# A change to a kernel

A Trainium2 kernel in Tile. Each change is traced through the code before it is run; then its result is given, and at the end why.

## The inputs

From the reference program:

~~~python
D_MODEL = 1024
BATCH = 1
SEQ = 1024
DEPTH = 2
HEAD_DIM = 64
ROPE_THETA = 10000.0
Q_BLOCK = 128
NORM_EPS = 1e-6
NEG_INF = -1e30
BIG = 1e30
NSA_HEADS = 8
NSA_GROUPS = 2
NSA_HPG = NSA_HEADS // NSA_GROUPS
CMP_BLOCK = 32
CMP_STRIDE = 16
SEL_BLOCK = 64
SEL_TOPK = 16
WINDOW = 512
NSA_Q_CHUNK = 64
DIFF_HEADS = 4
DIFF_VDIM = 2 * HEAD_DIM
SB_HEADS = D_MODEL // HEAD_DIM
SB_WIDTH = SB_HEADS * HEAD_DIM
FFN_HIDDEN = -(-(8 * D_MODEL) // (3 * 256)) * 256
NSA_Q_W = NSA_HEADS * HEAD_DIM
NSA_KV_W = NSA_GROUPS * HEAD_DIM
NSA_GATE_W = 3 * NSA_HEADS
DIFF_QK_W = DIFF_HEADS * 2 * HEAD_DIM
DIFF_V_W = DIFF_HEADS * DIFF_VDIM
EVEN_SIZES = (NSA_Q_W, NSA_KV_W, NSA_KV_W, NSA_KV_W, NSA_KV_W, NSA_KV_W, NSA_KV_W,
              NSA_GATE_W, DIFF_QK_W, DIFF_QK_W, DIFF_V_W)
EVEN_IN = sum(EVEN_SIZES)
EVEN_OUT = NSA_HEADS * HEAD_DIM + DIFF_HEADS * DIFF_VDIM
N_EVEN = (DEPTH + 1) // 2
N_ODD = DEPTH // 2
kernel_name = "nsa_diff_stickbreaking_hybrid"
def setup_inputs(seed: int = 0) -> dict:
    key = jax.random.key(seed)
    ks = jax.random.split(key, 24)
    d = D_MODEL
    return {
        "x": _nrm(ks[0], (BATCH, SEQ, d), 1.0),
        "norm_mix": 1.0 + _nrm(ks[1], (DEPTH, d), 0.02),
        "norm_ffn": 1.0 + _nrm(ks[2], (DEPTH, d), 0.02),
        "norm_final": 1.0 + _nrm(ks[3], (d,), 0.02),
        "even_w_in": _nrm(ks[4], (N_EVEN, d, EVEN_IN), d ** -0.5),
        "even_w_out": _nrm(ks[5], (N_EVEN, EVEN_OUT, d), EVEN_OUT ** -0.5),
        "cmp_pos_k": _nrm(ks[6], (N_EVEN, CMP_BLOCK, HEAD_DIM), 0.3),
        "cmp_w_k": _nrm(ks[7], (N_EVEN, CMP_BLOCK * HEAD_DIM, HEAD_DIM), (CMP_BLOCK * HEAD_DIM) ** -0.5),
        "cmp_pos_v": _nrm(ks[8], (N_EVEN, CMP_BLOCK, HEAD_DIM), 0.3),
        "cmp_w_v": _nrm(ks[9], (N_EVEN, CMP_BLOCK * HEAD_DIM, HEAD_DIM), (CMP_BLOCK * HEAD_DIM) ** -0.5),
        "diff_lq1": _nrm(ks[10], (N_EVEN, HEAD_DIM), 0.1),
        "diff_lk1": _nrm(ks[11], (N_EVEN, HEAD_DIM), 0.1),
        "diff_lq2": _nrm(ks[12], (N_EVEN, HEAD_DIM), 0.1),
        "diff_lk2": _nrm(ks[13], (N_EVEN, HEAD_DIM), 0.1),
        "diff_subln": 1.0 + _nrm(ks[14], (N_EVEN, DIFF_VDIM), 0.02),
        "odd_w_in": _nrm(ks[15], (N_ODD, d, 3 * SB_WIDTH), d ** -0.5),
        "odd_w_out": _nrm(ks[16], (N_ODD, SB_WIDTH, d), SB_WIDTH ** -0.5),
        "ffn_w_gate": _nrm(ks[17], (DEPTH, d, FFN_HIDDEN), d ** -0.5),
        "ffn_w_up": _nrm(ks[18], (DEPTH, d, FFN_HIDDEN), d ** -0.5),
        "ffn_w_down": _nrm(ks[19], (DEPTH, FFN_HIDDEN, d), FFN_HIDDEN ** -0.5),
    }
def setup_inputs(seed=0):
    import zlib
    import numpy as np
    out = dict(_drawn_inputs(seed))
    spreads = {}
    factors = {'norm_ffn': 3.044,
     'norm_final': 3.002,
     'cmp_pos_k': 8.0,
     'diff_lq1': 8.0,
     'diff_subln': 4.751}
    for name, (base, spread) in spreads.items():
        noise = np.random.default_rng([zlib.crc32(name.encode()), seed]).standard_normal(out[name].shape)
        drawn = base * np.exp(spread * noise) if base else spread * noise
        out[name] = __import__('jax').numpy.asarray(drawn.astype(out[name].dtype))
    for name, factor in factors.items():
        out[name] = (out[name] * factor).astype(out[name].dtype)
    return out
~~~

## The kernel

This version passes the check below. Parts that the changes do not touch are left out, as marked.

~~~python
import math
from contextlib import ExitStack
import numpy as np
import concourse.bass as bass
import concourse.tile as tile
from concourse import mybir
from concourse.masks import make_identity
from concourse._compat import with_exitstack
F32 = mybir.dt.float32
F32R = mybir.dt.float32r
BF16 = mybir.dt.bfloat16
AF = mybir.ActivationFunctionType
ALU = mybir.AluOpType
AX = mybir.AxisListType
PSUM = bass.MemoryType.PSUM
DRAM = bass.MemoryType.DRAM
S = 1024
D = 1024
NT = S // 128
KT = D // 128
FH = 2816
HT = FH // 128
KE = 6
NE = 1024
EPS = 1e-6
NEG = -1e30
PAIRED = (0, 4, 1, 5, 2, 6, 3, 7)
LAM_INIT = 0.8 - 0.6 * math.exp(-0.3 * 0)
SCALE = 64 ** -0.5
# ... lines 30 to 32 left out
def trunk(ctx: ExitStack, tc: tile.TileContext, x, norm_mix, norm_ffn, norm_final,
# ... lines 34 to 39 left out
    cp = ctx.enter_context(tc.tile_pool(name="cp", bufs=1))
    hp = ctx.enter_context(tc.tile_pool(name="hp", bufs=1))
    wp = ctx.enter_context(tc.tile_pool(name="wp", bufs=3))
    ps = ctx.enter_context(tc.tile_pool(name="ps", bufs=2, space=PSUM))
    dp = ctx.enter_context(tc.tile_pool(name="dp", bufs=1, space=DRAM))
    def pool(name, bufs):
        return tc.tile_pool(name=name, bufs=bufs, reuse_waits="tile")
    def ps_s(name):
        return ps.tile([128, 2, 512], F32, name=name, tag="s", bufs=2)
    def ps_t(name):
        return ps.tile([128, 512], F32, name=name, tag="t", bufs=3)
    def ps_o(name):
        return ps.tile([128, 512], F32, name=name, tag="o", bufs=1)
    def ps_pj(name):
        return ps.tile([128, 512], F32, name=name, tag="t", bufs=3)
    def ps_s0(name):
        return ps_s(name)[:, 0, :]
    lone = (ps_s0, ps_o, ps_s0)
    ident = cp.tile([128, 128], F32, name="ident")
    make_identity(nc, ident)
    ident_r = cp.tile([128, 128], F32R, name="ident_r")
    nc.vector.tensor_copy(ident_r, ident)
    ident_b = cp.tile([128, 128], BF16, name="ident_b")
    nc.vector.tensor_copy(ident_b, ident)
    zero = cp.tile([128, 128], F32, name="zero")
    nc.vector.memset(zero, 0.0)
    def mask_tile(name, pattern, base, cmul, op, shape):
        m = cp.tile(shape, BF16, name=name)
        nc.gpsimd.memset(m, 0.0)
        nc.gpsimd.affine_select(m, m, pattern=pattern, compare_op=op, fill=NEG,
                                base=base, channel_multiplier=cmul)
        return m
# ... lines 72 to 74 left out
    def load_w(src, row0, nkt, segs, name, lo_eng=None, wpool=None):
        n = sum(w for _, w in segs)
        kpu = min(nkt, 1024 // n)
        units = []
        for k0 in range(0, nkt, kpu):
            kn = min(kpu, nkt - k0)
            raw = wp.tile([128, 1024], F32, name=f"{name}r{k0}", tag="raw", bufs=3)
            rv = raw[:, :kn * n].rearrange("p (k n) -> p k n", n=n)
            c = 0
            for off, w in segs:
                nc.sync.dma_start(
                    rv[:, :, c:c + w],
                    src[row0 + k0 * 128:row0 + (k0 + kn) * 128, off:off + w]
                    .rearrange("(k p) n -> p k n", p=128))
                c += w
            hi = (wpool or wp).tile([128, 1024], F32R, name=f"{name}h{k0}", tag="whi")
            lo = (wpool or wp).tile([128, 1024], F32R, name=f"{name}l{k0}", tag="wlo")
            nc.gpsimd.tensor_scalar(hi[:, :kn * n], raw[:, :kn * n], 1.0, 1.0,
                                    op0=ALU.mult, op1=ALU.mult)
            (lo_eng or nc.vector).tensor_tensor(lo[:, :kn * n], raw[:, :kn * n],
                                    hi[:, :kn * n].bitcast(F32), op=ALU.subtract)
            units.append((hi, lo))
        def at(kt):
            hi, lo = units[kt // kpu]
            j = (kt % kpu) * n
            return hi[:, j:j + n], lo[:, j:j + n]
        return at
    def mm3(o, a, b, start, stop, onto=False):
        nc.tensor.matmul(o, a[0], b[0], start=start, stop=False, skip_group_check=onto)
        nc.tensor.matmul(o, a[0], b[1], start=False, stop=False, skip_group_check=onto)
        nc.tensor.matmul(o, a[1], b[0], start=False, stop=stop, skip_group_check=onto)
    def unit8(name, b, f, hl):
        return hp.tile([128, 4, 512], F32R, name=name, tag=f"h{b}{f}{hl}")
    def new_hf(name, f):
        return tuple([unit8(f"{name}{hl}{f}{b}", b, f, hl) for b in range(2)] for hl in "hl")
    def new_h(name):
        return [new_hf(name, f) for f in range(2)]
    def h_tok(h, kt, tt):
        hi, lo = h[tt // 4]
        c = (tt % 4) * 128
        return hi[kt // 4][:, kt % 4, c:c + 128], lo[kt // 4][:, kt % 4, c:c + 128]
    def h_half(h, kt, f):
        return h[f][0][kt // 4][:, kt % 4, :], h[f][1][kt // 4][:, kt % 4, :]
    def alt(pf, i):
        return pf[i % len(pf)] if pf else None
    def proj_tok(h, tt, w, n, name, p=None):
        o = ps_pj(name) if p is None else p(name)
        for kt in range(KT):
            mm3(o[:, :n], h_tok(h, kt, tt), w(kt), kt == 0, kt == KT - 1)
        return o
    zc = cp.tile([128, 1], F32, name="zc")
    nc.vector.memset(zc, 0.0)
    mhalf = cp.tile([128, 1], F32, name="mhalf")
    nc.vector.memset(mhalf, -0.5)
    def rstd_of(sp, ss, n, name):
        v = sp.tile([128, 1], F32, name=f"{name}v", tag="rsv", bufs=4)
        nc.vector.tensor_scalar(v, ss, 1.0 / n, EPS, op0=ALU.mult, op1=ALU.add)
        r = sp.tile([128, 1], F32, name=f"{name}r", tag="rsr", bufs=4)
        nc.gpsimd.tensor_tensor(r, v, mhalf, op=ALU.pow)
        return r
    def load_gain(sp, row, name, tag="gain", bufs=1):
        g = sp.tile([128, D], F32, name=name, tag=tag, bufs=bufs)
        nc.sync.dma_start(g, row.partition_broadcast(128))
        return g
    def norm_tile(sp, xt, gain, name, tag="ny", bufs=2):
        y = sp.tile([128, D], F32, name=f"{name}y", tag=tag, bufs=bufs)
        ss = sp.tile([128, 1], F32, name=f"{name}ss", tag="nss", bufs=4)
        nc.scalar.activation(y, xt, AF.Square, accum_out=ss)
        r = rstd_of(sp, ss, D, name)
        nc.vector.scalar_tensor_tensor(y, xt, r, gain, op0=ALU.mult, op1=ALU.mult)
        return y
    def put_h(h, y, tt, name):
        for b in range(2):
            t = ps_t(f"{name}t{b}")
            tv = t.rearrange("p (k c) -> p k c", c=128)
            for k in range(4):
                nc.tensor.transpose(tv[:, k, :], y[:, (b * 4 + k) * 128:(b * 4 + k + 1) * 128], ident)
            hi, lo = h[tt // 4]
            c = (tt % 4) * 128
            hs = hi[b][:, :, c:c + 128]
            nc.scalar.copy(hs, tv)
            nc.vector.tensor_tensor(lo[b][:, :, c:c + 128], tv, hs.bitcast(F32), op=ALU.subtract)
# ... lines 157 to 173 left out
    def like(p, sv, c0, nk):
        v = p[:, c0:c0 + nk]
        return v if len(sv.shape) == 2 else v.rearrange("p (b n) -> p b n", b=2)
    def softmax(sm, sv, pv, name, clamp=False):
        nmx = sm.tile([128, 1], F32, name=f"{name}m", tag="nmx", bufs=8)
# ... lines 179 to 182 left out
        rs = sm.tile([128, 1], F32, name=f"{name}s", tag="rs", bufs=8)
# ... lines 184 to 186 left out
        r = sm.tile([128, 1], F32, name=f"{name}r", tag="rr", bufs=8)
        nc.vector.reciprocal(r, rs)
        return rs, r
    def run_segments(segs):
        pend = []
        def push(u):
            pend.append(u)
            for st in range(4):
                for d in range(min(len(pend), 6)):
                    v = pend[-1 - d]
                    if v and v[st] and v[4][st] == d:
                        v[st]()
        for units, fills, n, skip, *spread in segs:
            work = list(fills)
            taken = 0
            def step():
                while work:
                    try:
                        next(work[0])
                        return True
                    except StopIteration:
                        work.pop(0)
                return False
            for i, u in enumerate(units):
                push(u)
                want = -(-(spread or [n])[0] * (i + 1 - skip) // max(1, len(units) - skip))
# ... lines 213 to 218 left out
    oT_d = dp.tile([KT, 128, S], F32, name="oT_d")
    x1_d = dp.tile([S, D], F32, name="x1_d")
    def even_attention(op):
# ... lines 222 to 226 left out
        sub = ap.tile([128, 128], F32, name="sub", bufs=1)
        nlam = ap.tile([128, 1], F32, name="nlam", bufs=1)
        h = new_h("ha")
        with pool("na", 2) as np_:
            for tt in range(NT):
                xt = np_.tile([128, D], F32, name=f"xa{tt}", tag="xa", bufs=3)
# ... lines 233 to 237 left out
        rope = a0.tile([128, NT, 160], F32, name="rope", bufs=1)
        nc.sync.dma_start(rope, rope_tab.rearrange("(t p) c -> p t c", p=128))
        gates = a0.tile([128, NT, 24], F32, name="gates", bufs=1)
        m_cmp = a0.tile([128, NT, 128], BF16, name="m_cmp", bufs=1)
        nc.gpsimd.memset(m_cmp, 0.0)
        nc.gpsimd.affine_select(m_cmp, m_cmp, pattern=[[128, NT], [-16, 128]],
                                compare_op=ALU.is_ge, fill=NEG, base=-31, channel_multiplier=1)
        w_in = even_w_in[0]
        def rope_on(src, n, tt, dst, name, scaled=False):
            nh = n // 64
            t1 = a0.tile([128, 256], F32, name=f"{name}t1", tag="rt1", bufs=1)
            t2 = a0.tile([128, 256], F32, name=f"{name}t2", tag="rt2", bufs=1)
# ... lines 250 to 258 left out
            nc.vector.tensor_tensor(
                t2[:, :n].rearrange("p (h t d) -> p h t d", t=2, d=32),
                src.rearrange("p (h t d) -> p h t d", t=2, d=32)[:, :, ::-1, :],
                ssn.rearrange("p h (t d) -> p h t d", t=2), op=ALU.mult)
            nc.gpsimd.tensor_tensor(dst, t1[:, :n], t2[:, :n], op=ALU.add)
        def q_chunk(c0, name, done, pf=None):
            w = load_w(w_in, 0, KT, [(c0, 256)], name, nc.gpsimd)
            q = ap.tile([128, NT, 256], F32, name=f"{name}qn", tag="qn", bufs=2)
            done(q)
            for tt in range(NT):
                o = proj_tok(h, tt, w, 256, f"{name}o{tt}", alt(pf, tt))
                rope_on(o[:, :256], 256, tt, q[:, tt, :], f"{name}_{tt}", True)
                yield
        def kv_chunk(segs, name, split_v, done, pf=None):
            w = load_w(w_in, 0, KT, segs, name, nc.gpsimd)
            ks = [ak.tile([128, S], F32R, name=f"{name}k{i}", tag="K", bufs=4) for i in range(2)]
            if split_v:
                vs = [av.tile([128, NT, 128], F32R, name=f"{name}v{i}", tag="V", bufs=4) for i in range(2)]
            else:
                vs = av.tile([128, NT, 128], F32, name=f"{name}v", tag="V", bufs=4)
            done((ks, vs))
            khls = []
            def k_stack(tt):
                t = ps_t(f"{name}kt{tt}").bitcast(F32R)
                for i in range(2):
                    nc.tensor.transpose(t[:, i * 128:(i + 1) * 128],
                                        khls[tt][:, i].rearrange("p a d -> p (a d)"), ident_r)
                for i in range(2):
                    nc.scalar.copy(ks[i][:, tt * 128:(tt + 1) * 128], t[:, i * 128:(i + 1) * 128].bitcast(F32))
            for tt in range(NT):
                o = proj_tok(h, tt, w, 256, f"{name}o{tt}", alt(pf, tt))
                kr = a0.tile([128, 128], F32, name=f"{name}kr{tt}", tag="kr")
                rope_on(o[:, :128], 128, tt, kr, f"{name}_{tt}")
                khl = a0.tile([128, 2, 2, 64], F32R, name=f"{name}khl{tt}", tag="khl", bufs=3)
# ... lines 293 to 310 left out
        kcst = a0.tile([128, 2, 192], F32R, name="kcst", bufs=1)
        vcst = a0.tile([128, 2, 128], F32R, name="vcst", bufs=1)
# ... lines 313 to 315 left out
        def compress():
            with pool("cm", 1) as cm:
                wk = cm.tile([128, 16, 64], F32, name="wk")
                wv = cm.tile([128, 16, 64], F32, name="wv")
                nc.sync.dma_start(wk, cmp_w_k[0].rearrange("(j p) c -> p j c", p=128))
                nc.sync.dma_start(wv, cmp_w_v[0].rearrange("(j p) c -> p j c", p=128))
                pos = cm.tile([16, 2, 128], F32, name="pos")
                nc.sync.dma_start(pos[:, 0, :], cmp_pos_k[0].rearrange("(j o) d -> j (o d)", o=2))
                nc.sync.dma_start(pos[:, 1, :], cmp_pos_v[0].rearrange("(j o) d -> j (o d)", o=2))
                posT = cm.tile([128, 2, 16], F32, name="posT")
# ... lines 326 to 330 left out
                nat = ap.tile([128, NT, 256], F32, name="cnat", tag="qn", bufs=2)
# ... lines 332 to 336 left out
                lam4 = cm.tile([128, 4, 64], F32, name="lam4", bufs=1)
                for i, a in enumerate((diff_lq1, diff_lk1, diff_lq2, diff_lk2)):
                    nc.sync.dma_start(lam4[:, i, :], a[0].partition_broadcast(128))
                lamp = cm.tile([128, 2, 64], F32, name="lamp", bufs=1)
                nc.vector.tensor_tensor(lamp, lam4[:, 0::2, :], lam4[:, 1::2, :], op=ALU.mult)
                lam2 = cm.tile([128, 2], F32, name="lam2", bufs=1)
# ... lines 343 to 348 left out
                for i, wc in enumerate((wk, wv)):
                    a2 = cm.tile([128, 2, S], F32, name=f"a2{i}", tag="a2")
# ... lines 351 to 360 left out
                    xx = cm.tile([128, 16, 2, 64], F32, name=f"xx{i}")
# ... lines 362 to 376 left out
                    else:
                        vt = cm.tile([64, 128], F32, name="vcT")
# ... lines 379 to 385 left out
        def q_stack(q, qb, p, name):
# ... lines 387 to 389 left out
            qh = ap.tile([128, 2, 2, 64], F32R, name=f"{name}qh", tag="qh", bufs=2)
            ql = ap.tile([128, 2, 2, 64], F32R, name=f"{name}ql", tag="ql", bufs=2)
# ... lines 392 to 398 left out
            st = ap.tile([128, 2, 2, 128], F32R, name=f"{name}qs", tag="qs", bufs=2)
            nc.scalar.copy(st, t.bitcast(F32).rearrange("p (i j c) -> p i j c", i=2, j=2))
            return [(st[:, i, 0, :], st[:, i, 1, :]) for i in range(2)]
        def pv2(o, ptiles, blocks, first, last, name):
            ap = at_
            n = len(blocks)
            for b in range(0, n, 2):
# ... lines 406 to 412 left out
                ph = ap.tile([128, 512], F32R, name=f"{name}ph{b}", tag="pth", bufs=3)
                pl = ap.tile([128, 512], F32R, name=f"{name}pl{b}", tag="ptl", bufs=3)
# ... lines 415 to 421 left out
        def nsa_units(g, q, ks, vs, kw, vw):
            ap = at_
            def unit(qb, p, box, sel):
# ... lines 425 to 429 left out
                def s0():
                    if not sel:
                        box["qs"] = q_stack(q(), qb, p, nm)
                def s1():
                    qs = box["qs"]
                    kst = (ks if sel else kw)()
                    for i in range(2):
# ... lines 437 to 448 left out
                        pt = ap.tile([128, S], F32, name=f"{nm}p{i}", tag="P", bufs=6)
# ... lines 450 to 458 left out
                def s2():
# ... lines 460 to 466 left out
                    if sel:
                        tmp = ap.tile([64, 256], F32, name=f"{nm}ot", tag="otmp", bufs=1)
                        nc.scalar.copy(tmp, o[64:128, :])
                        os_ = ap.tile([128, 128], F32, name=f"{nm}os", tag="ost", bufs=2)
# ... lines 471 to 482 left out
        def diff_units(hd, q, k, v):
            ap = at_
            def unit(qb):
# ... lines 486 to 488 left out
                def s0():
                    box["qs"] = q_stack(q(), qb, hd % 2, nm)
                def s1():
                    qs = box["qs"]
                    pts, sums, recs = [], [], []
                    for m in range(2):
# ... lines 495 to 498 left out
                        pt = ap.tile([128, S], F32, name=f"{nm}p{m}", tag="P", bufs=6)
# ... lines 500 to 503 left out
                    c2 = sm.tile([128, 1], F32, name=f"{nm}c2", tag="c2")
# ... lines 505 to 508 left out
                def s2():
                    p0, vv = box["p"], v()
                    o = ps_o(f"{nm}o")[:, :128]
                    for b in range(0, qb + 1, 4):
# ... lines 513 to 517 left out
                        pt = ap.tile([128, 512], F32, name=f"{nm}pT{b}", tag="pth", bufs=3)
# ... lines 519 to 522 left out
                    on = ap.tile([128, 128], F32, name=f"{nm}on", tag="on")
                    nc.scalar.copy(on, o)
                    ss = sm.tile([128, 1], F32, name=f"{nm}ss", tag="dss")
                    sq = ap.tile([128, 128], F32, name=f"{nm}sq", tag="dsq")
                    nc.scalar.activation(sq, on, AF.Square, scale=box["r"], accum_out=ss)
                    rst = rstd_of(sm, ss, 128, nm)
                    c1 = sm.tile([128, 1], F32, name=f"{nm}c1", tag="c1")
# ... lines 530 to 532 left out
                def s3():
                    t = ps_t(f"{nm}ot")
                    nc.tensor.transpose(t[:, :128], box["on"], ident)
                    if hd == 3:
                        op.put_last(t[:, :128], slice(0, 128), qb * 128, 128)
                        return
                    os_ = ap.tile([128, 128], F32, name=f"{nm}os", tag="ost", bufs=2)
                    nc.scalar.copy(os_, t[:, :128])
                    nc.sync.dma_start(oT_d[4 + hd, :, qb * 128:(qb + 1) * 128], os_)
# ... lines 542 to 546 left out
        def fill_q(key, c0, pf=None):
            return q_chunk(c0, key, lambda v: st.__setitem__(key, v), pf)
        def fill_kv(key, segs, split_v, pf=None):
            return kv_chunk(segs, key, split_v, lambda v: st.__setitem__(key, v), pf)
        def fill_d(hd):
            return fill_kv(f"dk{hd}", [(DK0 + hd * 128, 128), (DV0 + hd * 128, 128)], False)
        def nsa(g):
            return nsa_units(g, lambda: st[f"q{g}"], lambda: st["ks"][0][g], lambda: st["ks"][1][g],
                             lambda: st["kw"][0][g], lambda: st["kw"][1][g])
        def diff(hd):
            return diff_units(hd, lambda: st[f"dq{hd // 2 * 2}"], lambda: st[f"dk{hd}"][0],
                              lambda: st[f"dk{hd}"][1])
        xr = []
        def stage(j):
            if not xr:
                xr.append(ap.tile([128, NT, 256], F32, name="xr", tag="qn", bufs=2))
            return xr[0][:, j % NT, :]
        early = op.early(fill_d(3), 4, stage)
        run_segments([
            ([], [fill_kv("ks", [(KS0, 256)], True, lone), fill_kv("kw", [(KW0, 256)], True, lone),
# ... lines 567 to 574 left out
    class OutProj:
        def __init__(self, o_dram, w_src, res, part, name):
            self.o, self.w, self.res, self.part, self.name, self.h = o_dram, w_src, res, part, name, [None, None]
        def half(self, f):
            if self.h[f] is None:
                self.h[f] = new_hf(self.name, f)
            return self.h[f]
        def put_last(self, src, pr, c0, n):
            hi, lo = self.half(c0 // 512)
            c = c0 % 512
            hs = hi[1][pr, 3, c:c + n]
            nc.scalar.copy(hs, src)
            nc.vector.tensor_tensor(lo[1][pr, 3, c:c + n], src, hs.bitcast(F32), op=ALU.subtract)
        def load(self, f, k0, kn):
            hi, lo = self.half(f)
            for k in range(k0, k0 + kn, 2):
                n = min(2, k0 + kn - k)
                raw = wp.tile([128, 2, 512], F32, name=f"{self.name}r{f}{k}", tag="raw", bufs=3)[:, :n, :]
                nc.sync.dma_start(raw, self.o[k:k + n, :, f * 512:(f + 1) * 512].rearrange("k p c -> p k c"))
                hs = hi[k // 4][:, k % 4:k % 4 + n, :]
                nc.gpsimd.tensor_scalar(hs, raw, 1.0, 1.0, op0=ALU.mult, op1=ALU.mult)
                nc.vector.tensor_tensor(lo[k // 4][:, k % 4:k % 4 + n, :], raw, hs.bitcast(F32),
                                        op=ALU.subtract)
        def early(self, chunk, n0, stage):
            for _ in range(n0):
                next(chunk)
                yield
            name = self.name
            pieces = [(0, k) for k in range(0, KE, 2)]
            for _ in chunk:
                if pieces:
                    f, k = pieces.pop(0)
                    self.load(f, k, min(2, KE - k))
                yield
            for f, k in pieces:
                self.load(f, k, min(2, KE - k))
            pieces = [(1, k) for k in range(0, KE, 2)]
            for c in range(NE // 256):
                w = load_w(self.w, 0, KE, [(c * 256, 256)], f"{name}w{c}")
                for tt in range(NT):
                    if pieces:
                        f, k = pieces.pop(0)
                        self.load(f, k, min(2, KE - k))
                    rows, cols = slice(tt * 128, (tt + 1) * 128), slice(c * 256, (c + 1) * 256)
                    xr = stage(c * NT + tt)
                    nc.sync.dma_start(xr, self.res[rows, cols])
                    o = ps_pj(f"{name}o{c}{tt}")
                    for kt in range(KE):
                        mm3(o[:, :256], h_tok(self.h, kt, tt), w(kt), kt == 0, kt == KE - 1)
                    nc.vector.tensor_tensor(xr, o[:, :256], xr, op=ALU.add)
                    nc.sync.dma_start(self.part[rows, cols], xr)
                    yield
        def rest(self):
            for f in range(2):
                self.load(f, KE, KT - 1 - KE)
                yield
        def late(self, xs):
            h, name = self.h, self.name
            for tt in PAIRED:
                rows = slice(tt * 128, (tt + 1) * 128)
                if NE < D:
                    nc.sync.dma_start(xs[tt][:, NE:], self.res[rows, NE:])
                nc.sync.dma_start(xs[tt][:, :NE], self.part[rows, :NE])
            if NE < D:
                w0 = load_w(self.w, 0, KT, [(NE, D - NE)], f"{name}w3")
            ws = [load_w(self.w, KE * 128, KT - KE, [(c * 512, min(512, NE - c * 512))], f"{name}x{c}")
                  for c in range(2)]
            for tt in PAIRED:
                if NE < D:
                    o = proj_tok(h, tt, w0, D - NE, f"{name}p{tt}", ps_pj)
                    xv = xs[tt][:, NE:]
                    nc.vector.tensor_tensor(xv, o[:, :D - NE], xv, op=ALU.add)
                s = ps_s(f"{name}q{tt}")
                for b in range(2):
                    n = min(512, NE - b * 512)
                    for kt in range(KE, KT):
                        mm3(s[:, b, :n], h_tok(h, kt, tt), ws[b](kt - KE), kt == KE, kt == KT - 1)
                    xv = xs[tt][:, b * 512:b * 512 + n]
                    nc.vector.tensor_tensor(xv, s[:, b, :n], xv, op=ALU.add)
    xm_d = dp.tile([S, D], F32, name="xm_d")
    t_d = [dp.tile([4, 128, HT // 2, 512], F32, name=f"t_d{i}") for i in range(2)]
    GROUPS = ((0, 6), (6, HT // 2))
    LEFT = ("a11", "a12", "a22", "s1", "s2", "s3", "s4")
    act_d = {(k, g): dp.tile([4, 128, k1 - k0, 128], F32, name=f"act_d{k}{g}")
             for k in LEFT for g, (k0, k1) in enumerate(GROUPS)}
    def round_to(eng, dst, src):
        if eng is nc.scalar:
            nc.scalar.copy(dst, src)
        else:
            eng.tensor_scalar(dst, src, 1.0, 1.0, op0=ALU.mult, op1=ALU.mult)
    def rest_of(eng, dst, src, hi):
        eng.tensor_tensor(dst, src, hi.bitcast(F32), op=ALU.subtract)
    def ffn(layer, op, name, last):
        with pool(f"{name}fq", 1) as fq:
            h = {}
            def block(key, f=None, b=None):
                h[key] = [unit8(f"{name}{key}{hl}", b, f, hl) if f is not None else
                          fq.tile([128, 4, 512], F32R, name=f"{name}{key}{hl}", tag=f"q{key}{hl}") for hl in "hl"]
# ... lines 673 to 679 left out
            with pool(f"{name}fx", 1) as fx:
                ffn_prep(layer, op, name, fx, h)
            with pool(f"{name}fp", 2) as fp:
                for p in range(HT // 2):
                    gate_up(layer, p, name, fp, h)
                down(layer, name, fq, fp, last)
    def ffn_prep(layer, op, name, fx, h):
        xs = {tt: fx.tile([128, D], F32, name=f"{name}x{tt}") for tt in PAIRED}
        op.late(xs)
        gain = load_gain(fx, norm_ffn[layer], f"{name}g")
        for j in range(4):
            c = slice(j * 128, (j + 1) * 128)
            tv = {}
            for i, tt in enumerate((j, j + 4)):
                nc.sync.dma_start(xm_d[tt * 128:(tt + 1) * 128, :], xs[tt])
                y = norm_tile(fx, xs[tt], gain, f"{name}n{tt}")
                for b in range(2):
                    t = (ps_o if i and b else ps_t)(f"{name}p{tt}{b}")
                    tv[b, i] = t.rearrange("p (k c) -> p k c", c=128)
                    for k in range(4):
                        nc.tensor.transpose(tv[b, i][:, k, :], y[:, (b * 4 + k) * 128:(b * 4 + k + 1) * 128], ident)
            def split(key, src, hi_eng, lo_eng):
                hi, lo = (v[:, :, c] for v in h[key])
                round_to(hi_eng, hi, src)
                rest_of(lo_eng, lo, src, hi)
            split("b11", tv[0, 0], nc.scalar, nc.vector)
            split("b21", tv[1, 0], nc.scalar, nc.vector)
            b12 = fx.tile([128, 4, 128], F32, name=f"{name}b12{j}", tag="b12", bufs=2)
            nc.scalar.copy(b12, tv[0, 1])
            ts = {k: fx.tile([128, 4, 128], F32, name=f"{name}{k}{j}", tag=k, bufs=2) for k in ("t1", "t2", "t3", "t4")}
            nc.vector.tensor_tensor(ts["t1"], b12, tv[0, 0], op=ALU.subtract)
            nc.vector.tensor_tensor(ts["t2"], tv[1, 1], ts["t1"], op=ALU.subtract)
            nc.vector.tensor_tensor(ts["t3"], tv[1, 1], b12, op=ALU.subtract)
            nc.vector.tensor_tensor(ts["t4"], tv[1, 0], ts["t2"], op=ALU.subtract)
            split("b22", tv[1, 1], nc.scalar, nc.vector)
            for k in ("t2", "t3", "t1", "t4"):
                split(k, ts[k], nc.scalar, nc.vector if j == 3 else nc.gpsimd)
    def gate_up(layer, p, name, fp, h):
        def weights(src, nm):
            raw = []
            for b in range(2):
                r = wp.tile([128, 1024], F32, name=f"{nm}r{b}", tag="raw", bufs=3).rearrange("p (k n) -> p k n", n=256)
                nc.sync.dma_start(r, src[b * 512:(b + 1) * 512, p * 256:(p + 1) * 256].rearrange("(k p) n -> p k n", p=128))
                raw.append(r)
            a11, a21, a12, a22 = (raw[b][:, :, i * 128:(i + 1) * 128] for b in range(2) for i in range(2))
            w = {}
            hl = fp.tile([128, 2, 4, 128], F32R, name=f"{nm}a", tag="wa", bufs=2)
            hl = [hl[:, i] for i in range(2)]
            round_to(nc.scalar, hl[0], a11)
            rest_of(nc.vector, hl[1], a11, hl[0])
            w["a11"] = [(hl[0][:, k, :], hl[1][:, k, :]) for k in range(4)]
            def two(keys, src, wpool, tag, hi_eng, bufs):
                hi, lo = (wpool.tile([128, 1024], F32R, name=f"{nm}{keys[0]}{x}", tag=tag + t, bufs=bufs)
                          .rearrange("p (k n) -> p k n", n=256) for x, t in (("h", "hi"), ("l", "lo")))
                round_to(hi_eng, hi, src)
                rest_of(nc.vector, lo, src, hi)
                for i, key in enumerate(keys):
                    cs = slice(i * 128, (i + 1) * 128)
                    w[key] = [(hi[:, k, cs], lo[:, k, cs]) for k in range(4)]
            two(("a12", "a22"), raw[1], wp, "w", nc.scalar, 3)
            u1, u2 = (fp.tile([128, 4, 256], F32, name=f"{nm}u{i}", tag="wu", bufs=2) for i in range(2))
            s2, s3, s1, s4 = u1[:, :, 0:128], u1[:, :, 128:256], u2[:, :, 0:128], u2[:, :, 128:256]
            nc.vector.tensor_tensor(s1, a21, a22, op=ALU.add)
            nc.vector.tensor_tensor(s2, s1, a11, op=ALU.subtract)
            nc.vector.tensor_tensor(s3, a11, a21, op=ALU.subtract)
            two(("s2", "s3"), u1, fp, "vw", nc.scalar, 3)
            nc.vector.tensor_tensor(s4, a12, s2, op=ALU.subtract)
            two(("s1", "s4"), u2, fp, "vw", nc.scalar, 3)
            return w
        def product(src, nm):
            w = weights(src, nm)
            a, c, b = ps_s(f"{nm}oa")[:, 0, :], ps_t(f"{nm}oc"), ps_t(f"{nm}ob")
            ea = fp.tile([128, 2, 512], F32, name=f"{nm}ea", tag="ea", bufs=3)
            e = {k: fp.tile([128, 512], F32, name=f"{nm}e{k}", tag=f"e{k}", bufs=n) for k, n in ((4, 3), (7, 1))}
            e[1], e[2] = ea[:, 0], ea[:, 1]
            def times(o, left, right, start):
                for k in range(4):
                    r = tuple(v[:, k, :] for v in h[right])
                    mm3(o, w[left][k], r, start and k == 0, k == 3, not start)
            times(a, "a11", "b11", True)
            nc.scalar.copy(e[1], a)
            times(c, "a12", "b21", True)
            nc.vector.tensor_tensor(e[1], c, e[1], op=ALU.add)
            times(a, "s2", "t2", False)
            nc.scalar.copy(e[2], a)
            times(b, "s3", "t3", True)
            nc.scalar.copy(e[7], b)
            times(a, "s1", "t1", False)
            nc.vector.tensor_tensor(e[4], a, e[7], op=ALU.add)
            times(b, "a22", "t4", False)
            nc.vector.tensor_tensor(e[2], b, e[2], op=ALU.add)
            times(a, "s4", "b22", False)
            return [e[1], a, e[2], e[4]]
        g = product(ffn_w_gate[layer], f"{name}g{p}")
        u = product(ffn_w_up[layer], f"{name}u{p}")
        def store(key, v):
            q = p // 6
            nc.sync.dma_start(act_d[key, q][:, :, p - q * 6, :].rearrange("t p c -> p t c"),
                              v.rearrange("p (t c) -> p t c", c=128))
        ec, ed = (fp.tile([128, 2, 512], F32, name=f"{name}{x}{p}", tag=x, bufs=1) for x in ("ec", "ed"))
# ... lines 780 to 787 left out
        s1, s2, s4 = ec[:, 1], ed[:, 0], ed[:, 1]
        nc.vector.tensor_tensor(s1, av["a21"], av["a22"], op=ALU.add)
        store("s1", s1)
        nc.vector.tensor_tensor(s2, s1, av["a11"], op=ALU.subtract)
# ... lines 792 to 796 left out
        for c in range(2):
            r = wp.tile([128, 1024], F32, name=f"{name}t{p}{c}", tag="raw", bufs=3).rearrange("p (j n) -> p j n", n=256)
            for i in range(2):
                rows = slice((2 * p + i) * 128, (2 * p + i + 1) * 128)
                nc.sync.dma_start(r[:, 2 * i:2 * i + 2, :], ffn_w_down[layer][rows, :]
                                  .rearrange("k (j n) -> k j n", j=2)[:, :, c * 256:(c + 1) * 256])
            b11, b12, b21, b22 = (r[:, i, :] for i in range(4))
# ... lines 804 to 806 left out
            nc.vector.tensor_tensor(b21, b21, b22, op=ALU.subtract)
            nc.sync.dma_start(t_d[layer][:, :, p, c * 256:(c + 1) * 256].rearrange("t k n -> k t n"), r)
    def down(layer, name, fq, fp, last):
        nk = HT // 2
        w_down = ffn_w_down[layer].rearrange("(q i k) n -> i k q n", i=2, k=128)
        c = {}
        plan = (("a11", (0, 0), ((0, 0), (0, 1), (1, 0), (1, 1))),
# ... lines 814 to 820 left out
        def weights(m):
            right = plan[m][1]
            w[m] = []
            for u in range(0, nk, 2):
                if u % 4 == 0:
                    i = u // 4
                    if m % 2:
                        hl = [unit8(f"{name}d{m}{i}{x}", (1, 1, 0)[i], (1, 0, 1)[i], x) for x in "hl"]
                    else:
                        hl = [fq.tile([128, 4, 512], F32R, name=f"{name}d{m}{i}{x}", tag=f"q{('b21', 't3', 't1')[i]}{x}")
                              for x in "hl"]
                n = min(2, nk - u)
                raw = wp.tile([128, 1024], F32, name=f"{name}dr{m}{u}", tag="raw", bufs=3)[:, :n * 512]
                raw = raw.rearrange("p (k n) -> p k n", n=512)
                if isinstance(right, tuple):
                    bi, bj = right
                    nc.sync.dma_start(raw, w_down[bi][:, u:u + n, bj * 512:(bj + 1) * 512])
                else:
                    nc.sync.dma_start(raw, t_d[layer][right, :, u:u + n, :])
                hi, lo = (v[:, u % 4:u % 4 + n, :] for v in hl)
                round_to(nc.scalar, hi, raw)
                rest_of(nc.vector, lo, raw, hi)
                w[m].append((u, (hi, lo)))
                yield
        def weight(m, k):
            hi, lo = w[m][k // 2][1]
            return hi[:, k % 2, :], lo[:, k % 2, :]
        def load_act(s):
            m, t = divmod(s, 4)
            whole = s % 2 and m < 6
            if whole:
                both = [hp.tile([128, nk, 128], F32R, name=f"{name}a{s}{x}", tag=f"h00{x}") for x in "hl"]
            out_ = []
            for g, (k0, k1) in enumerate(GROUPS):
                raw = fp.tile([128, 1024], F32, name=f"{name}ar{s}{g}", tag="wu", bufs=2)[:, :(k1 - k0) * 128]
                raw = raw.rearrange("p (k c) -> p k c", c=128)
                nc.sync.dma_start(raw, act_d[plan[m][0], g][t])
                hi, lo = [v[:, k0:k1, :] for v in both] if whole else \
                    [fp.tile([128, k1 - k0, 128], F32R, name=f"{name}a{s}{g}{x}", tag=f"vw{x}", bufs=3) for x in ("hi", "lo")]
# ... lines 860 to 863 left out
        prep = weights(0)
        next(prep)
        acts = load_act(0)
        for _ in prep:
# ... lines 868 to 870 left out
        for m, (_, _, into) in enumerate(plan):
            prep = weights(m + 1) if m < 6 else iter(())
            for t in range(4):
                if m == 0:
                    for tt in (t, t + 4):
                        where, tag = home.get(tt, (fp, "ea"))
                        c[tt] = where.tile([128, D], F32, name=f"{name}c{tt}", tag=tag, bufs=1 if tag in ("ec", "ed") else 3)
# ... lines 878 to 883 left out
                for f, j in into:
                    cv = c[f * 4 + t][:, j * 512:(j + 1) * 512]
                    nc.vector.tensor_tensor(cv, o, cv, op=ALU.add)
                for _ in range(2 if t < 2 else 1):
                    next(prep, None)
                if m >= 5:
                    done((m - 5) * 4 + t, c[(m - 5) * 4 + t])
# ... lines 891 to 895 left out
    o2T_d = dp.tile([KT, 128, S], F32, name="o2T_d")
    x2_d = dp.tile([S, D], F32, name="x2_d")
    x3_d = dp.tile([S, D], F32, name="x3_d")
    def sb_attention(h, op):
        w_in = odd_w_in[0]
        with pool("sv", 2) as sv_, pool("sq", 2) as sq, pool("sa", 2) as sa:
            vbox, qbox = {}, {}
            def v_chunk(i, pf=None):
                w = load_w(w_in, 0, KT, [(2 * D + i * 256, 256)], f"sv{i}", nc.gpsimd)
                vs = [sv_.tile([128, NT, 2, 128], F32R, name=f"sv{i}{j}", tag="V", bufs=3) for j in range(2)]
                vbox[2 * i], vbox[2 * i + 1] = vs
                for tt in range(NT):
                    o = proj_tok(h, tt, w, 256, f"svo{i}{tt}", alt(pf, tt))
                    for j in range(2):
                        src = o[:, j * 128:(j + 1) * 128].rearrange("p (h d) -> p h d", d=64)
                        nc.scalar.copy(vs[j][:, tt, :, 0:64], src)
                        nc.vector.tensor_tensor(vs[j][:, tt, :, 64:128], src,
                                                vs[j][:, tt, :, 0:64].bitcast(F32), op=ALU.subtract)
                    yield
            def qk_chunk(i, pf=None, by_half=False):
                qc = sq.tile([128, 2, S], F32R, name=f"qc{i}", tag="qc", bufs=2)
                kst = [sq.tile([128, S], F32R, name=f"ks{i}{hh}", tag="kst", bufs=4) for hh in range(2)]
# ... lines 918 to 921 left out
                for j, f in order:
                    if j not in ws:
                        ws[j] = load_w(w_in, 0, KT, [(j * D + i * 128, 128)], f"sqk{i}{j}", nc.gpsimd)
                    w = ws[j]
                    o = (alt(pf, f) or ps_pj)(f"sqo{i}{j}{f}")
                    for kt in range(KT):
                        mm3(o, w(kt), h_half(h, kt, f), kt == 0, kt == KT - 1)
                        if kt == 3:
                            yield
                    sl = slice(f * 512, (f + 1) * 512)
                    if j == 0:
# ... lines 933 to 936 left out
                    else:
                        kc = sa.tile([128, 2, 512], F32R, name=f"kc{i}{f}", tag="kc", bufs=1)
                        nc.scalar.copy(kc[:, 0, :], o)
                        nc.vector.tensor_tensor(kc[:, 1, :], o, kc[:, 0, :].bitcast(F32), op=ALU.subtract)
                        for hh in range(2):
                            for q in range(2):
                                nc.sync.dma_start(kst[hh][q * 64:(q + 1) * 64, sl].bitcast(F32),
                                                  kc[hh * 64:(hh + 1) * 64, q, :].bitcast(F32))
                    yield
            def unit(i, hh, c):
                nm = f"b{i}{hh}{c}"
                pts = []
                def s0():
                    qst = sa.tile([128, 2, 256], F32R, name=f"{nm}qs", tag="qs", bufs=3)
                    for r in range(2):
                        nc.sync.dma_start(qst[r * 64:(r + 1) * 64].bitcast(F32),
                                          qbox[i][0][hh * 64:(hh + 1) * 64, :, c * 256:(c + 1) * 256].bitcast(F32))
                    pts.append(qst)
                def s1():
                    qst = pts.pop()
                    kst = qbox[i][1][hh]
                    for qb in (2 * c, 2 * c + 1):
# ... lines 959 to 962 left out
                        e = sa.tile([128, (c + 1) * 256], F32, name=f"{nm}e{qb}", tag=f"E{c}", bufs=2)
                        m = sa.tile([128, (c + 1) * 256], F32, name=f"{nm}m{qb}", tag=f"M{c}", bufs=1)
# ... lines 965 to 971 left out
                def s2():
# ... lines 973 to 975 left out
                    for b in range(0, nb, 2):
# ... lines 977 to 986 left out
                        ph = sa.tile([128, 512], F32R, name=f"{nm}ph{b}", tag="pth", bufs=3)
                        pl = sa.tile([128, 512], F32R, name=f"{nm}pl{b}", tag="ptl", bufs=3)
                        nc.scalar.copy(ph[:, :w], t[:, :w])
                        nc.vector.tensor_tensor(pl[:, :w], t[:, :w], ph[:, :w].bitcast(F32), op=ALU.subtract)
                        if lastb:
                            pd = sa.tile([128, 128], F32, name=f"{nm}pd{b}", tag="ptd", bufs=1)
# ... lines 993 to 1000 left out
                    tmp = sa.tile([128, 256], F32, name=f"{nm}ot", tag="otmp")
# ... lines 1002 to 1011 left out
            def stage(j):
                if not xr:
                    xr.append(sa.tile([128, 4, 256], F32, name="xr", tag="kc", bufs=1))
                return xr[0][:, j % 4, :]
# ... lines 1016 to 1031 left out
    def norm_in_place(fd, x, gain, name):
        junk = fd.tile([128, D], BF16, name=f"{name}y", tag="e4", bufs=3)
        ss = fd.tile([128, 1], F32, name=f"{name}ss", tag="nss", bufs=4)
        nc.scalar.activation(junk, x, AF.Square, accum_out=ss)
        r = rstd_of(fd, ss, D, name)
        nc.vector.scalar_tensor_tensor(x, x, r, gain, op0=ALU.mult, op1=ALU.mult)
    def mid(fd):
        gain = load_gain(fd, norm_mix[1], "gainC", "wa", 2)
        def done(tt, x):
            nc.sync.dma_start(x2_d[tt * 128:(tt + 1) * 128, :], x)
            norm_in_place(fd, x, gain, f"nc{tt}")
        def put(tt, y):
            if not hbox:
                hbox.append(new_h("hc"))
            put_h(hbox[0], y, tt, f"pc{tt}")
        return done, put
    def fin(fd):
        gain = load_gain(fd, norm_final, "gainF", "wa", 2)
        def done(tt, x):
            norm_in_place(fd, x, gain, f"nf{tt}")
            nc.sync.dma_start(out_d[tt * 128:(tt + 1) * 128, :], x)
        return done, lambda tt, y: None
# ... lines 1054 to 1057 left out
_INS = ["x", "norm_mix", "norm_ffn", "norm_final", "even_w_in", "even_w_out",
# ... lines 1059 to 1061 left out
def _rope_table():
    inv = (1.0 / (np.float32(10000.0) ** (np.arange(0, 64, 2, dtype=np.float32) / np.float32(64)))).astype(np.float32)
    ang = np.arange(S, dtype=np.float32)[:, None] * inv[None, :]
    c, s = np.cos(ang), np.sin(ang)
    return np.ascontiguousarray(np.concatenate([c, -s, s, -s * np.float32(SCALE), s * np.float32(SCALE)], axis=1).astype(np.float32))
def kernel(**inputs):
# ... lines 1068 to 1071 left out
    for name in _INS:
        a = np.ascontiguousarray(inputs[name])
        arrays[f"in_{name}_dram"] = a
        args.append(nc.dram_tensor(f"in_{name}_dram", a.shape, mybir.dt.from_np(a.dtype), kind="ExternalInput").ap())
    a = _rope_table()
    arrays["in_rope_dram"] = a
    args.append(nc.dram_tensor("in_rope_dram", a.shape, mybir.dt.from_np(a.dtype), kind="ExternalInput").ap())
    args.append(nc.dram_tensor("out_0_dram", (1, S, D), F32, kind="ExternalOutput").ap())
# ... lines 1080 to 1084 left out
~~~

## The check

Each version is built for the chip and then run in the instruction-level simulator with its race detector on. The run must end, and the outputs must be finite and agree with the reference within bounds. A version can fail by a data race, a semaphore race, a deadlock, NaN or inf, wrong values, a read of memory that it has not written, or a refusal by the build. The simulator fills memory that was never written with NaN and refuses most reads of bytes that still belong to an earlier tile. Tile gives a tile its slot at its first write; tiles of one tag take their slots in the order in which the code first writes them, while other ready work may be reordered; a deadlock over slots is found when the kernel is built. The race detector takes semaphore waits and drains, with what follows from them, as order. Queue order serves between TensorE's matmuls and transposes, except in the row-tile case below; on another engine it does not order a compute instruction's write after an earlier compute instruction's read, whatever the distance. It also counts as data races, when nothing orders them, two engines on one PSUM bank and 32-partition quadrant, reads included; two matmuls from different row tiles of one tiling mode into one bank and quadrant; and two Pool instructions in which different Q7 cores both read or both write the same 16 partitions, the cores being counted from each operand's start partition. A wait on an engine's compute instruction covers its earlier compute instructions. Most reads of SBUF or PSUM bytes last written under another tensor's name are refused, padding included.

## Change 1, to the kernel above

~~~diff
--- before.py
+++ after.py
@@ -217,7 +217,7 @@
         for _ in range(5):
             push(None)
     oT_d = dp.tile([KT, 128, S], F32, name="oT_d")
-    x1_d = dp.tile([S, D], F32, name="x1_d")
+    x1_d = [dp.tile([128, D], F32, name=f"x1_d{i}") for i in range(NT)]
     def even_attention(op):
         a0 = ctxA.enter_context(pool("a0", 2))
         ak = ctxA.enter_context(pool("ak", 2))
@@ -611,18 +611,18 @@
             pieces = [(1, k) for k in range(0, KE, 2)]
             for c in range(NE // 256):
                 w = load_w(self.w, 0, KE, [(c * 256, 256)], f"{name}w{c}")
-                for tt in range(NT):
+                for i, tt in enumerate(PAIRED):
                     if pieces:
                         f, k = pieces.pop(0)
                         self.load(f, k, min(2, KE - k))
                     rows, cols = slice(tt * 128, (tt + 1) * 128), slice(c * 256, (c + 1) * 256)
-                    xr = stage(c * NT + tt)
+                    xr = stage(c * NT + i)
                     nc.sync.dma_start(xr, self.res[rows, cols])
                     o = ps_pj(f"{name}o{c}{tt}")
                     for kt in range(KE):
                         mm3(o[:, :256], h_tok(self.h, kt, tt), w(kt), kt == 0, kt == KE - 1)
                     nc.vector.tensor_tensor(xr, o[:, :256], xr, op=ALU.add)
-                    nc.sync.dma_start(self.part[rows, cols], xr)
+                    nc.sync.dma_start(self.part[tt][:, cols], xr)
                     yield
         def rest(self):
             for f in range(2):
@@ -634,7 +634,7 @@
                 rows = slice(tt * 128, (tt + 1) * 128)
                 if NE < D:
                     nc.sync.dma_start(xs[tt][:, NE:], self.res[rows, NE:])
-                nc.sync.dma_start(xs[tt][:, :NE], self.part[rows, :NE])
+                nc.sync.dma_start(xs[tt][:, :NE], self.part[tt][:, :NE])
             if NE < D:
                 w0 = load_w(self.w, 0, KT, [(NE, D - NE)], f"{name}w3")
             ws = [load_w(self.w, KE * 128, KT - KE, [(c * 512, min(512, NE - c * 512))], f"{name}x{c}")
@@ -649,8 +649,8 @@
                     n = min(512, NE - b * 512)
                     for kt in range(KE, KT):
                         mm3(s[:, b, :n], h_tok(h, kt, tt), ws[b](kt - KE), kt == KE, kt == KT - 1)
-                    xv = xs[tt][:, b * 512:b * 512 + n]
-                    nc.vector.tensor_tensor(xv, s[:, b, :n], xv, op=ALU.add)
+                xv = xs[tt][:, :NE]
+                nc.vector.tensor_tensor(xv, s.rearrange("p b n -> p (b n)")[:, :NE], xv, op=ALU.add)
     xm_d = dp.tile([S, D], F32, name="xm_d")
     t_d = [dp.tile([4, 128, HT // 2, 512], F32, name=f"t_d{i}") for i in range(2)]
     GROUPS = ((0, 6), (6, HT // 2))
@@ -713,7 +713,7 @@
             nc.vector.tensor_tensor(ts["t4"], tv[1, 0], ts["t2"], op=ALU.subtract)
             split("b22", tv[1, 1], nc.scalar, nc.vector)
             for k in ("t2", "t3", "t1", "t4"):
-                split(k, ts[k], nc.scalar, nc.vector if j == 3 else nc.gpsimd)
+                split(k, ts[k], nc.scalar, nc.vector if j > 1 else nc.gpsimd)
     def gate_up(layer, p, name, fp, h):
         def weights(src, nm):
             raw = []
@@ -748,7 +748,7 @@
             return w
         def product(src, nm):
             w = weights(src, nm)
-            a, c, b = ps_s(f"{nm}oa")[:, 0, :], ps_t(f"{nm}oc"), ps_t(f"{nm}ob")
+            a, c = ps_s(f"{nm}oa")[:, 0, :], ps_t(f"{nm}oc")
             ea = fp.tile([128, 2, 512], F32, name=f"{nm}ea", tag="ea", bufs=3)
             e = {k: fp.tile([128, 512], F32, name=f"{nm}e{k}", tag=f"e{k}", bufs=n) for k, n in ((4, 3), (7, 1))}
             e[1], e[2] = ea[:, 0], ea[:, 1]
@@ -760,6 +760,8 @@
             nc.scalar.copy(e[1], a)
             times(c, "a12", "b21", True)
             nc.vector.tensor_tensor(e[1], c, e[1], op=ALU.add)
+            yield
+            b = ps_t(f"{nm}ob")
             times(a, "s2", "t2", False)
             nc.scalar.copy(e[2], a)
             times(b, "s3", "t3", True)
@@ -769,9 +771,16 @@
             times(b, "a22", "t4", False)
             nc.vector.tensor_tensor(e[2], b, e[2], op=ALU.add)
             times(a, "s4", "b22", False)
-            return [e[1], a, e[2], e[4]]
-        g = product(ffn_w_gate[layer], f"{name}g{p}")
-        u = product(ffn_w_up[layer], f"{name}u{p}")
+            yield [e[1], a, e[2], e[4]]
+        g, u = product(ffn_w_gate[layer], f"{name}g{p}"), product(ffn_w_up[layer], f"{name}u{p}")
+        next(g)
+        if p:
+            g = next(g)
+            next(u)
+        else:
+            next(u)
+            g = next(g)
+        u = next(u)
         def store(key, v):
             q = p // 6
             nc.sync.dma_start(act_d[key, q][:, :, p - q * 6, :].rearrange("t p c -> p t c"),
@@ -895,7 +904,7 @@
         put(7, c[7])
     o2T_d = dp.tile([KT, 128, S], F32, name="o2T_d")
     x2_d = dp.tile([S, D], F32, name="x2_d")
-    x3_d = dp.tile([S, D], F32, name="x3_d")
+    x3_d = [dp.tile([128, D], F32, name=f"x3_d{i}") for i in range(NT)]
     def sb_attention(h, op):
         w_in = odd_w_in[0]
         with pool("sv", 2) as sv_, pool("sq", 2) as sq, pool("sa", 2) as sa:
~~~

### Trace

1. The hunks in order.
   - `x1_d` becomes a list of NT=8 DRAM tiles [128, D], names `x1_d0..7`.
   - `early`: the token loop runs over `enumerate(PAIRED)`; `stage(c * NT + i)`; the store goes to `self.part[tt][:, cols]`.
   - `late`: the load reads `self.part[tt][:, :NE]`.
   - `late`: the two adds per tile become one add over [128, 1024], reading both banks of `s`.
   - `ffn_prep`: `split` of t1..t4 at j=2 moves its low part from Pool to Vector.
   - `product`: becomes a generator; `b` is taken after the first yield; gate and up are interleaved for p=0.
   - `x3_d` becomes a list like `x1_d`.

2. DRAM lists. The pool `dp` has bufs=1 and the tag defaults to a name; here the names are explicit, `x1_d0` to `x1_d7`. Does a comprehension make the eight share one slot? `t_d = [dp.tile(..., name=f"t_d{i}") for i in range(2)]` is the same form in one pool with bufs=1, and both of its tiles are live: gate_up writes `t_d[layer]` for layers 0 and 1. With layers used in succession, sharing might have been survivable there. `act_d` is decisive: 14 tiles are created by one comprehension, all are written in gate_up before down reads any, and they have differing shapes. The passing kernel keeps all 14 apart. The eight tiles are made in the same form, so they stay apart as well.

3. Users of `x1_d` and `x3_d`. The printed users of the partial result are `self.part[rows, cols]` in `early` and `self.part[rows, :NE]` in `late`, both edited. Constructor calls such as `OutProj(oT_d, ..., x1_d, ...)` are on left-out lines (222 to 226, 1016 to 1031 or 1054 to 1057). If `x1_d` were `part`, passing the list works unchanged. The residual `self.res[rows, cols]` is still sliced as a 2-D tensor; it would be `x` or `x2_d`, which remain tensors. The names fit, since `mid` stores `x2_d`, which is layer 1's residual. No left-out line is edited, so a call that indexed these two would fail; the printed lines show only the `part` role.

4. `early` values. PAIRED = (0,4,1,5,2,6,3,7) covers each tt once. For c=0: i=0,tt=0; i=1,tt=4; middle i=4,tt=2; last i=7,tt=7. For c=3, i=7: cols 768:1024. NE//256 = 4, so each part tile gets all 1024 columns before `late` reads it.
   Is the `h` half present when tt=4 comes second? `h_tok(self.h, kt, tt)` takes `h[1]`, filled by `load(1, k, 2)`. Pieces for f=1 are k=0,2,4, popped one per token tile before the matmuls. At i=0, load(1,0,2) runs; at i=1 (tt=4), load(1,2,2) runs, and then the matmuls read kt=0..5 of half 1. Slices k=4,5 are loaded only at i=2.

5. Following that. `KE = 6`; at tt=4 `mm3(o[:, :256], h_tok(self.h, kt, tt), w(kt), ...)` for kt=4 reads `hi[1][:, 0, 0:128]` and kt=5 reads `hi[1][:, 1, 0:128]` of half 1's unit b=1. The writer is `self.load(1, 4, 2)`: `hs = hi[4 // 4][:, 0:2, :]`, traced one iteration later. In the old order tt=0,1,2 emptied the pieces, and tt=4 came after all three; the old order was sound.
   Does anything else write those bytes earlier? The loop before, `pieces = [(0, k) ...]`, fills half 0 only. `put_last` writes `hi[1][pr, 3, c:c+n]`, index k=3 of unit 1, which is kt=7. `rest` loads from KE=6 for KT-1-KE = 1, so kt=6. None touches kt=4 or 5 of half 1.
   Could the tile allocation itself be filled? `new_hf` only calls `hp.tile`, with no write. The unit tile `h{1}{1}{h,l}` is a slot whose earlier holder was the tile of `new_h("ha")`, with the same tag and bufs=1.

6. What the read meets. Tile tracks dependencies by access history in traced order, so a matmul traced before the writer has no RAW edge to it; the later load gets a WAR edge on the matmul instead. The tile gets its slot at its first write. If half 1's unit b=1 has been written at k=3 by `put_last` already, the slot is held and columns kt=4,5 hold bytes last written under the `ha` tile's name, which the simulator refuses. If nothing has been written, the read precedes the first write altogether. Either way those bytes are not this tile's.
   The same holds for the odd layer's OutProj, as `early` is shared.

7. `stage`. Index c*NT+i taken modulo NT or 4 gives the same rotation as before; closed.

8. Merged add. `s` is [128,2,512] fp32, flattened to 1024 contiguous elements over two banks. One PSUM input and one SBUF input is legal on Vector, and both banks are written by the b loop before it.

9. `split` at j=2. Vector reads `ts[k]` and `hi` in SBUF and writes F32R `lo`, as at j=3. Legal.

10. Generators. For p=0: next(g) loads the gate weights and runs two products; next(u) does the same for up; g finishes, then u. Tag "s" bufs=2 holds `a` of g and u. Tag "t" bufs=3 takes c_g, c_u, b_g, b_u, in first-write order. c_g is released after its add, before b_u needs a slot. Tag "vw" is heavier: each `weights` takes two pairs, tags `vwhi` and `vwlo`, bufs=3. Gate writes (s2,s3),(s1,s4); up needs two more, making four against three. Up's fourth waits for gate's first pair to be released by `times(b,"s3","t3")`, a TensorE instruction traced after next(u). Up's a11 and a12 products use other tiles ("wa" bufs=2, "w" bufs=3), so TensorE reaches gate's s2 and s3 without up's fourth pair. "wu" bufs=2 does cycle: u2 of up waits on Vector and Scalar readers. `round_to` of up's fourth pair is traced before gate's e[2] copy, but gate's matmuls into `a` for "s2" need `scalar.copy(e[1], a)`, traced earlier, and s3 needs only `b`. No cycle appears.
   For p≥1, g finishes before u begins, as before.

11. Weighing. The moved token order makes the second iteration of `early` read kt=4,5 of half 1 one iteration before their load is traced. This occurs on every schedule, and no printed line fills those bytes earlier. The other hunks hold on the printed lines. The forecast is a refused read of bytes never written under this tile's name.

Verdict before the run: it reads memory that it has not written, or goes out of bounds (chance of passing: 4 in 100).

### Result

The version read memory that it had not written, or went out of bounds.

~~~text
RuntimeError: Attempt to read data for sbuf tensor oah11_10143 (id: 2048) accessed memory that's potentially conflicting with
  - hah11_157 (line 107, id: 22)
~~~

## Trying a fix

Steps 5 and 6 found this fault. `oah11_10143` (id 2048) is the output projection's high tile for half 1, block 1. The bytes still belong to `hah11_157` (line 107, id 22). A repair must keep `tt=4` behind `load(1, 4, 2)`; only `c=0` has pending loads.

~~~diff
--- before.py
+++ after.py
@@ -612,5 +612,5 @@
             for c in range(NE // 256):
                 w = load_w(self.w, 0, KE, [(c * 256, 256)], f"{name}w{c}")
-                for i, tt in enumerate(PAIRED):
+                for i, tt in enumerate(PAIRED if c else range(NT)):
                     if pieces:
                         f, k = pieces.pop(0)
~~~

At c=0 the tokens run 0, 1, 2, so all three pieces of half 1 are loaded before token 4, and each load keeps its old place behind the stores to its source. Columns c=1 to 3, the last of which completes each part tile, keep the paired order. The rotation by i is unchanged. The remaining risk is a fault hidden so far: left-out users of the DRAM lists, or slot waits in the interleaved gate and up products at p=0. Chance of passing: 88 in 100.

The patched version passed the check.

The run confirms that `range(NT)` at `c` = 0 clears the refused read; the patched version was not run on a chip. It cures the fault, since each load is again traced before the matmuls that read it. It gives up the paired token order for `c` = 0 alone. The other hunks passed together with it, but none was tested alone. `early` is written once, in `OutProj`, so no second place needs mending; the odd layer's call of it is on left-out lines.

## Why change 1 failed

The deciding rule is the check's: most reads of bytes that still belong to an earlier tile are refused, and this matmul's is one of them. Tile orders accesses by the order in which the code traces them, so a load traced one trip later cannot be put before the matmul. Before the change, `range(NT)` reached `tt` = 4 on the fifth trip, two trips after the last load.

A chip would be harmed (not run): by the code, the matmuls for `tt` = 4, `kt` = 4 and 5, columns 0:256, would multiply whatever the slot then held, likely old `ha` data, into `part`.

The trace in hindsight. Steps 4 and 5 decided it and hold. Step 6 left open whether `put_last` had already claimed the slot; the message names the old holder but does not settle that. Step 6 also carried the fault to the odd layer, which the failing run did not show separately. Step 3 rested on left-out constructor calls for `x1_d` and `x3_d`, and step 10 weighed a deadlock over slots. The patched version keeps the DRAM lists, the merged add and the generators, so those doubts are settled for the build and the simulator.

To carry over. When a loop that also issues staged loads is reordered, list for each trip which load has been traced and which slices the trip reads; a permuted index can reach data before its load is traced.
